# A change to a kernel

A Trainium2 kernel in raw Bass. Each change is traced through the code before it is run; then its result is given, and at the end why.

## The inputs

From the reference program:

~~~python
D_MODEL = 1024
BATCH = 1
SEQ = 512
DEPTH = 2
POOL_WIDTH = D_MODEL // 4
FOURIER_WIDTH = D_MODEL // 4
ATTN_WIDTH = D_MODEL // 2
POOL_WINDOWS = (2, 4, 8, 16)
N_POOL_GROUPS = len(POOL_WINDOWS)
POOL_GROUP_DIM = POOL_WIDTH // N_POOL_GROUPS
N_FOURIER_GROUPS = 4
FOURIER_GROUP_DIM = FOURIER_WIDTH // N_FOURIER_GROUPS
ATTN_HEADS = 4
ATTN_HEAD_DIM = ATTN_WIDTH // (2 * ATTN_HEADS)
ATTN_V_DIM = 2 * ATTN_HEAD_DIM
Q_BLOCK = 128
D_FF = 2816
IN_COLS = POOL_WIDTH + FOURIER_WIDTH + 3 * ATTN_WIDTH
NORM_EPS = 1e-6
HEAD_DIM = 64
N_HEADS_MOBA = 6
N_HEADS_DIL = 6
N_HEADS_MEM = 4
D_MOBA = N_HEADS_MOBA * HEAD_DIM
D_DIL = N_HEADS_DIL * HEAD_DIM
D_MEM = N_HEADS_MEM * HEAD_DIM
D_MIX = D_MOBA + D_DIL + D_MEM
D_IN = 4 * D_MOBA + 4 * D_DIL + 2 * D_MEM
N_MEM = 256
MOBA_BLOCK = 256
MOBA_TOPK = 3
MOBA_Q_CHUNK = 32
DIL_PATTERNS = ((128, 1), (512, 4), (2048, 16))
ROPE_THETA = 10000.0
EPS = 1e-6
_drawn_inputs = setup_inputs
def setup_inputs(seed=0):
    out = dict(first_inputs(seed))
    for name, value in second_inputs(seed + 1).items():
        if name != "x":
            out[name + "_2"] = value
    return out
def setup_inputs(seed=0):
    import zlib
    import numpy as np
    out = dict(_drawn_inputs(seed))
    spreads = {}
    factors = {'mem_2': 2.718, 'norm_g_2': 8.0, 'mem_norm_g_2': 8.0, 'qk_g_2': 8.0}
    for name, (base, spread) in spreads.items():
        noise = np.random.default_rng([zlib.crc32(name.encode()), seed]).standard_normal(out[name].shape)
        drawn = base * np.exp(spread * noise) if base else spread * noise
        out[name] = __import__('jax').numpy.asarray(drawn.astype(out[name].dtype))
    for name, factor in factors.items():
        out[name] = (out[name] * factor).astype(out[name].dtype)
    return out
~~~

## The kernel

This version passes the check below. Parts that the changes do not touch are left out, as marked.

~~~python
from contextlib import ExitStack
import math
import numpy as np
import concourse.bass as bass
from concourse import mybir
F32 = mybir.dt.float32
F32R = mybir.dt.float32r
ALU = mybir.AluOpType
ACT = mybir.ActivationFunctionType
AX_X = mybir.AxisListType.X
P = 128
D = 1024
T = 512
KB = D // P
TB = T // P
LAYERS = 2
FF = 2816
FB = FF // P
PANEL = 2048
LO_PARTS = 4
EPS = 1e-6
MASKED = -1e30
UP_PANELS = FB
DOWN_PANELS = FB // 2
FFN_PANELS = UP_PANELS + DOWN_PANELS
MIX_PANELS = 12
OUT_PANELS = 4
LAYER1_PANELS = 2 * FFN_PANELS + MIX_PANELS + OUT_PANELS
GROUPS = 8
LAYER2_PANELS = 2 * GROUPS + OUT_PANELS
BASE2 = LAYERS * LAYER1_PANELS
ALL_PANELS = BASE2 + LAYERS * LAYER2_PANELS
SPARE_PANELS = 2
DOWN_ORDER = [4, 5, 6, 7, 0, 1, 2, 3]
DONE_ORDER = [0, 1, 4, 6, 7, 5, 2, 3]
SUM_BANK = 4
HEADS1 = 4
UNITS1 = HEADS1 * TB
SLOPES = [2.0 ** (-8.0 * (i + 1) / HEADS1) for i in range(HEADS1)]
PAD = 8
WINDOWS = (2, 4, 8, 16)
TOE = 2 * T - P
G_FFN1, G_MIX, G_FFN2, G_POOL, G_HEAD, G_KEEP, G_LAM, NV1 = 0, 8, 16, 24, 26, 30, 31, 32
G_NORM, G_MEM, G_QK, NV2 = 0, 8, 16, 32
C_ID, C_MEAN, C_HALF, C_HEAD = range(4)
NC = 4 * P + 1
MIX_ORDER = (
    [("a", c, 0) for c in range(2)]
    + [("f", c, 1 if c else None) for c in range(2)]
    + [("q", c, 2 + c // 2 if c % 2 else None) for c in range(4)]
    + [("fc", t, 4 if t == 3 else None) for t in range(4)]
    + [("k", c, 5 + c // 2 if c % 2 else None) for c in range(4)]
    + [("v", t, 8 if t == 3 else None) for t in range(4)]
    + [("yf", c, 10 if c else None) for c in range(2)]
    + [("pool", c, None) for c in range(2)]
    + [("four", c, 11 if c else None) for c in range(2)]
)
BEFORE1 = 20
MIX_UNITS = [(kind, c, i % 4 if i < BEFORE1 else 2 + c, ends) for i, (kind, c, ends) in enumerate(MIX_ORDER)]
FILL_STEPS = {5: 20, 7: 21, 8: 22, 9: 23, 10: 24, 11: 25}
WHOLE = ("q", "k", "v")
NORMED = ("a", "f")
NU = len(MIX_UNITS)
NORMED_BEFORE = [sum(u[0] in NORMED for u in MIX_UNITS[:i]) for i in range(NU + 1)]
SPLIT_BEFORE = [sum(u[0] not in WHOLE for u in MIX_UNITS[:i]) for i in range(NU + 1)]
READY_BEFORE = [sum(u[3] is None for u in MIX_UNITS[:i]) for i in range(NU + 1)]
READY1 = READY_BEFORE[NU]
STEPS = 8
MEM_UNITS = 2 * TB
GROUP_PAIRS = GROUPS - 2
UNITS2 = MEM_UNITS + GROUP_PAIRS * TB
class Stage:
    def __init__(self, l, gi, branch):
        self.l, self.gi, self.branch = l, gi, branch
        self.memory = branch is None
        self.last = gi == GROUPS - 1
        if self.memory:
            self.every, self.widths = 1, [256] * MEM_UNITS
            self.u0, self.outs0 = UNITS2 * l, GROUPS * l
        else:
            self.every, self.widths = 2, [P * (b + 1) for b in range(TB)]
            self.u0 = UNITS2 * l + MEM_UNITS + TB * (gi - 2)
            self.outs0 = GROUPS * l + gi
LAG_ATT = 1
LAG_TR = 2
LAG_OUT = 3
LAG_Y = 4
Y_ORDER = [6, 7, 0, 1, 2, 3, 4, 5]
def lagged(here, before, s, lag):
    i = s - lag
    stage = here if i >= 0 else before
    i %= STEPS
    if stage is None or s - lag >= STEPS or i % stage.every:
        return None
    return stage, i // stage.every
def ends_group(u):
    return u % TB == TB - 1
def run_stages(l, step, producer, last=None, tail=None):
    before = None
    for gi in range(1, GROUPS):
        here = Stage(l, gi, None if gi == 1 else (gi - 2) // 3)
        produce = producer(l, gi) if gi + 1 < GROUPS else last
        for s in range(STEPS):
            step(here, before, s, produce)
        before = here
    for s in range(LAG_Y):
        step(None, before, s, tail)
# ... lines 108 to 145 left out
def build(nc, x, mem, stream, vecs1, vecs2, final_g, lamv, consts, dist, masks, recip, rope, out):
    ctx = ExitStack()
    with ctx:
        def sb(name, shape, dt=F32, stack=ctx):
            return stack.enter_context(nc.sbuf_tensor(name, shape, dt))
        def sem(name):
            return ctx.enter_context(nc.semaphore(name))
# ... lines 153 to 159 left out
        v1_all = sb("v1_all", [P, LAYERS * NV1])
# ... lines 161 to 169 left out
        ms = sb("ms", [P, 2, T])
        guess = sb("guess", [P, 2, T])
        newt = sb("newt", [P, 2, T])
        hraw = sb("hraw", [P, 2, T])
# ... lines 174 to 179 left out
        eps = cst[:, NC - 1:NC]
        def const(i):
            return cst[:, i * P:(i + 1) * P]
# ... lines 183 to 186 left out
        first = ExitStack()
# ... lines 188 to 192 left out
        q_sb = sb("q_sb", [P, HEADS1, T], F32, mix)
# ... lines 194 to 201 left out
        bias = sb("bias", [P, 2, TOE], F32, mix)
# ... lines 203 to 231 left out
        ps = ctx.enter_context(nc.psum_tensor("ps", [P, 8, 512], F32))
# ... lines 233 to 264 left out
        unit_lo = sem("unit_lo")
        pooled = sem("pooled")
        bias_ready = sem("bias_ready")
        s_scores = sem("s_scores")
        s_max = sem("s_max")
        s_exp = sem("s_exp")
        s_att = sem("s_att")
        s_tr = sem("s_tr")
        s_thi = sem("s_thi")
        s_o = sem("s_o")
        s_osq = sem("s_osq")
        s_osum = sem("s_osum")
        s_oguess = sem("s_oguess")
        s_y = sem("s_y")
        mem_sq = sem("mem_sq")
        mem_sum = sem("mem_sum")
        mem_guess = sem("mem_guess")
        mem_normed = sem("mem_normed")
        memh_ready = sem("memh_ready")
        chunk_ready = sem("chunk_ready")
        hn_in = sem("hn_in")
        hn_mm = sem("hn_mm")
        hn_ms = sem("hn_ms")
        hn_rot = sem("hn_rot")
        xs_ready = sem("xs_ready")
# ... lines 290 to 306 left out
        def _(sp):
            for s in range(2):
                sp.dma_start(raw[:, s, :], stream[s]).then_inc(raw_ready[s], 16)
            with sp.Fori(1, BASE2 // 2 + 1) as i:
                for s in range(2):
                    sp.wait_ge(lo_split, LO_PARTS * (2 * i + s - 1))
                    sp.dma_start(raw[:, bass.ds(s, 1), :],
                                 stream[bass.ds(2 * i + s, 1)].rearrange("a p n -> p a n")
                                 ).then_inc(raw_ready[s], 16)
            def turn(l, gi, j):
                rot = 12 * l + 2 * (gi - 2) + j
                sp.wait_ge(xs_ready, rot + 1)
                if rot:
                    sp.wait_ge(hn_rot, rot)
                for i in range(4):
                    o, n = 32 * i, 32 * (i ^ 1)
                    sp.dma_start(hraw[o:o + 32, 1, :], xs[n:n + 32, j, :]).then_inc(turned, 16)
            for p in range(BASE2 + 2, ALL_PANELS + SPARE_PANELS):
                sp.wait_ge(lo_split, LO_PARTS * (p - 1))
                sp.dma_start(raw[:, p % 2, :], stream[p]).then_inc(raw_ready[p % 2], 16)
                l, at = divmod(p - BASE2, LAYER2_PANELS)
                if at % 2 and 2 <= (at - 3) // 2 < GROUPS and l < LAYERS:
                    for j in range(2):
                        turn(l, (at - 3) // 2, j)
            for i in range(KB):
                sp.wait_ge(x_ready, 8 * (3 * LAYERS + LAYERS) + DONE_ORDER.index(i) + 1)
                sp.dma_start(out[:, i, :], x_sb[:, i, :]).then_inc(stored, 16)
            sp.wait_ge(stored, 16 * KB)
        @block.gpsimd
        def _(gp):
            with gp.Fori(0, (ALL_PANELS + SPARE_PANELS) // 2) as i:
                for s in range(2):
                    for part in range(LO_PARTS):
                        if part % 2 == 0:
                            gp.wait_ge(hi_split, 4 * i + 2 * s + part // 2 + 1)
                        c = slice(PANEL // LO_PARTS * part, PANEL // LO_PARTS * (part + 1))
                        gp.tensor_tensor(w_lo[:, s, c], raw[:, s, c], w_hi[:, s, c].bitcast(F32),
                                         ALU.subtract).then_inc(lo_split, 1)
        @block.tensor
        def _(pe):
            def three(dst, l_hi, l_lo, r_hi, r_lo, first, last):
                pe.matmul(dst, l_hi, r_hi, start=first, stop=False)
                pe.matmul(dst, l_hi, r_lo, start=False, stop=False)
                return pe.matmul(dst, l_lo, r_hi, start=False, stop=last)
            def panel(p):
                pe.wait_ge(lo_split, LO_PARTS * (p + 1))
            def part(p, q):
                pe.wait_ge(lo_split, LO_PARTS * p + q + 1)
# ... lines 355 to 368 left out
            def up(p, c, s):
                panel(p)
                w = [t[:, s, :].rearrange("p (k g n) -> p k g n", k=KB, g=2) for t in (w_hi, w_lo)]
                for k in range(KB):
                    for g in range(2):
                        mm = three(ps[:, 2 * (c % 2) + g, :], w[0][:, k, g, :], w[1][:, k, g, :],
                                   h_hi[:, k, :], h_lo[:, k, :], k == 0, k == KB - 1)
                mm.then_inc(panel_done, 1)
            def down(p, d, s, F, first=False, last=False):
                panel(p)
                w = [t[:, s, :].rearrange("p (f n) -> p f n", f=2) for t in (w_hi, w_lo)]
# ... lines 380 to 392 left out
                def two_up(i):
                    for c in range(2):
                        pe.wait_ge(gate_up_out, FB * F + 2 * i + c - 1)
                        up(p0 + 2 * i + c, c, (odd + c) % 2)
# ... lines 397 to 423 left out
            def project(j, g, s, k, i):
                w = [t[:, s, :].rearrange("p (k g n) -> p k g n", k=KB, g=2) for t in (w_hi, w_lo)]
                return three(ps[:, DONE_ORDER[2 * j + g], :], w[0][:, k, g, :], w[1][:, k, g, :],
                             h_hi[:, k, :], h_lo[:, k, :], i == 0, i == KB - 1)
            def mixer1(l, n, p0):
                lo0 = NU * l
                def finish(i, mm):
                    mm.then_inc(unit_ready if MIX_UNITS[i][3] is None else panel_done, 1)
                def free_bank(i):
                    pe.wait_ge(unit_lo, lo0 + i - 3)
                def feature_major(i, j):
                    w = [t[:, (j + 1) % 2, :].rearrange("p (k g n) -> p k g n", k=KB, g=2) for t in (w_hi, w_lo)]
                    for g in range(2):
                        if i + g >= 4:
                            free_bank(i + g)
                        for k in range(KB):
                            if g == 0 and k % 2 == 0:
                                part(p0 + j, k // 2)
                            mm = three(ps[:, MIX_UNITS[i + g][2], :], w[0][:, k, g, :], w[1][:, k, g, :],
                                       h_hi[:, k, :], h_lo[:, k, :], k == 0, k == KB - 1)
                        finish(i + g, mm)
                    return i + 2
# ... lines 446 to 481 left out
                def yf(p, e, c, ts):
                    w = [t[:, e, :].rearrange("p (t n) -> p t n", t=TB) for t in (w_hi, w_lo)]
                    s = slice(256 * c + P * e, 256 * c + P * e + P)
                    for t in ts:
                        if c == 0:
                            part(p, t)
                        mm = three(ps[:, 2 + c, :], fc_hi[:, t, s], fc_lo[:, t, s],
                                   w[0][:, t, :], w[1][:, t, :], e == 0 and t == 0, e == 1 and t == TB - 1)
                    return mm
                def fill(s):
                    if s < 8:
                        e, c, ts = s // 4, s // 2 % 2, range(2 * (s % 2), 2 * (s % 2) + 2)
                        mm = yf(p0 + 9 + e, e, c, ts)
                        if s == 3:
                            mm.then_inc(panel_done, 1)
                    elif s < 10:
                        c = s - 8
                        if c == 0:
                            part(p0 + 11, 1)
                        pe.wait_ge(unit_lo, lo0 + 21 + c)
                        pe.wait_ge(pooled, 2 * l + c + 1)
                        w = slice(512 + P * c, 512 + P * c + P)
                        mm = three(ps[:, 2 + c, :], w_hi[:, 0, w], w_lo[:, 0, w],
                                   m_hi[:, c, :], m_lo[:, c, :], True, True)
                    elif s < 12:
                        c = s - 10
                        pe.wait_ge(unit_lo, lo0 + 23 + c)
                        for k in range(2):
                            w = slice(256 * k + P * c, 256 * k + P * c + P)
                            mm = three(ps[:, 2 + c, :], w_hi[:, 0, w], w_lo[:, 0, w],
                                       f_hi[:, k, :], f_lo[:, k, :], k == 0, k == 1)
                    elif s >= UNITS1:
                        if s == UNITS1:
                            panel(p0 + MIX_PANELS)
                            pe.wait_ge(s_max, u0 + UNITS1)
                            pe.wait_ge(unit_lo, lo0 + NU)
                        for k in range(s - UNITS1, KB - 1 if s == UNITS1 + 5 else s - UNITS1 + 1):
                            if k >= 4:
                                pe.wait_ge(s_y, HEADS1 * l + k - 3)
                            for g in range(2):
                                project(0, g, 1, k, k)
                        if s == UNITS1 + 5:
                            panel(p0 + MIX_PANELS + 1)
                            for g in range(2):
                                if g:
                                    pe.wait_ge(s_oguess, HEADS1 * (l + 1))
                                for k in range(KB - 1):
                                    project(1, g, 0, k, k)
                    if s in FILL_STEPS:
                        finish(FILL_STEPS[s], mm)
                pe.wait_ge(unit_lo, lo0 + BEFORE1)
                u0 = UNITS1 * l
                for s in range(UNITS1 + 6):
                    if s < UNITS1:
                        h, b = units1[s]
                        if s >= 1:
                            pe.wait_ge(s_max, u0 + s)
                        for j in range(2):
                            r, c = slice(64 * j, 64 * j + 64), slice(P * b, P * b + P)
                            mm = pe.matmul(ps[:, j, :], q_sb[r, h, c], k_sb[r, h, :], start=True, stop=True)
                        mm.then_inc(s_scores, 1)
                    if 3 <= s <= UNITS1 + 2:
                        u = s - 3
                        pe.wait_ge(s_att, u0 + u + 1)
                        if u >= 2:
                            pe.wait_ge(s_thi, u0 + u - 1)
                        for kb in range(TB):
                            mm = pe.transpose(ps[:, 4 + u % 2, P * kb:P * kb + P],
                                              att1[:, u % 2, P * kb:P * kb + P], const(C_ID))
                        mm.then_inc(s_tr, 1)
                    if s >= 5 and (s - 5) % 2 == 1 and s - 5 < UNITS1:
                        h, b = units1[s - 5]
                        pe.wait_ge(s_thi, u0 + s - 4)
                        if h and b == 1:
                            pe.wait_ge(s_oguess, HEADS1 * l + h)
                        q = slice(P * (b - 1), P * (b + 1))
                        for kb in range(TB):
                            c = slice(P * h, P * h + P)
                            mm = pe.matmul(ps[:, 6 + h % 2, q], v_sb[:, kb, c], at_sb[:, kb, q],
                                           start=kb == 0, stop=kb == TB - 1)
                        mm.then_inc(s_o, 1)
                    if s >= 6 and (s - 6) % TB == TB - 1 and s - 6 < UNITS1:
                        h = (s - 6) // TB
                        pe.wait_ge(s_osq, HEADS1 * l + h + 1)
                        if h:
                            pe.wait_ge(s_y, HEADS1 * l + h)
                        pe.matmul(ps[:, 7 - h % 2, :], const(C_HEAD), sq[:, 0, :],
                                  start=True, stop=True).then_inc(s_osum, 1)
                    fill(s)
                project_out(p0 + MIX_PANELS, 1, lambda k: pe.wait_ge(s_y, HEADS1 * l + k - 3),
                            begun=(KB - 1, KB - 1, 0, 0))
            def chunk_slices(s):
                return [t[:, s, :].rearrange("p (k g n) -> p k g n", k=KB, g=2) for t in (w_hi, w_lo)]
            def mem_chunk(c, p, act_hi, act_lo, width):
                w = chunk_slices(c // 2)
                for k in range(KB):
                    if c % 2 == 0 and k % 2 == 0:
                        part(p + c // 2, k // 2)
                    mm = three(ps[:, c, 0:width], w[0][:, k, c % 2, :], w[1][:, k, c % 2, :],
                               act_hi[:, k, :], act_lo[:, k, :], k == 0, k == KB - 1)
                mm.then_inc(panel_done if c % 2 else chunk_ready, 1)
            def head_mean(G, j, width):
                pe.wait_ge(hn_in, 2 * G + j + 1)
                pe.matmul(ps[:, 5 + 2 * j, 0:width], const(C_HALF), sq[:, j, 0:width],
                          start=True, stop=True).then_inc(hn_mm, 1)
            def scores(stage, u):
                b, w = u % TB, slice(0, stage.widths[u])
                c = slice(P * b, P * b + P)
                for h in range(2):
                    r = slice(64 * h, 64 * h + 64)
                    if stage.memory:
                        q, k = mq[r, u // TB, c], km[r, u // TB, w]
                    else:
                        q, k = qk[r, 0, c], qk[r, 1, w]
                    mm = pe.matmul(ps[:, h, w], q, k, start=True, stop=True)
                return mm
            def outputs(stage, u):
                kbs = 2 if stage.memory else TB
                for kb in range(kbs):
                    for h in range(2):
                        r = slice(64 * h, 64 * h + 64)
                        if stage.memory:
                            c, v = slice(0, T), vm[:, kb, u // TB, h, r]
                        else:
                            c, v = slice(P * kb, T), vp[:, kb, h, r]
                        mm = pe.matmul(ps[r, 5, c], v, pt[:, h, kb, c], start=kb == 0, stop=kb == kbs - 1)
                return mm
# ... lines 609 to 654 left out
            def pieces(p, c, bank, ks):
                w = chunk_slices(p % 2)
                for k in ks:
                    if c == 0 and k % 2 == 0:
                        part(p, k // 2)
                    mm = three(ps[:, bank, :], w[0][:, k, c, :], w[1][:, k, c, :],
                               h_hi[:, k, :], h_lo[:, k, :], k == 0, k == KB - 1)
                if KB - 1 in ks:
                    mm.then_inc(panel_done if c else chunk_ready, 1)
            def producer(l, gi):
                base = BASE2 + LAYER2_PANELS * l
                G = GROUPS * l + gi + 1
# ... lines 667 to 671 left out
                def mean(j):
                    pe.matmul(ps[:, 7, :], const(C_HALF), sq[:, j, :], start=True, stop=True).then_inc(hn_mm, 1)
# ... lines 674 to 729 left out
                def tail(s):
                    if s > 3:
                        return
                    g = s // 2
                    if s == 0:
                        panel(p0 + 2 * GROUPS)
                        pe.wait_ge(t_max, UNITS2 * (l + 1))
                    for i in range(4) if s % 2 == 0 else range(4, KB - 1):
                        pe.wait_ge(y_ready, 8 * l + i + 1)
                        project(0, g, 0, Y_ORDER[i], i)
                def beside_last(s):
                    if s == 2:
                        panel(p0 + 2 * GROUPS + 1)
                    if s >= 2:
                        pe.wait_ge(y_ready, 8 * l + s - 1)
                        for g in range(2):
                            project(1, g, 1, Y_ORDER[s - 2], s - 2)
# ... lines 747 to 762 left out
        def _(act):
            def split(p, s):
                act.wait_ge(raw_ready[s], 8 * (p - s) + 16)
                for half in range(2):
                    c = slice(PANEL // 2 * half, PANEL // 2 * (half + 1))
                    act.activation(w_hi[:, s, c], raw[:, s, c], ACT.Copy).then_inc(hi_split, 1)
            def split_after(p, s):
                act.wait_ge(panel_done, p + 1)
                split(p + 2, s)
            def guesses(src, width, done):
                w = slice(0, width)
                act.activation(guess[:, 0, w], src, ACT.Abs_reciprocal_sqrt, bias=eps)
                act.activation(ms[:, 0, w], src, ACT.Identity, bias=eps)
                act.drain()
                act.activation(newt[:, 0, w], guess[:, 0, w], ACT.Square).then_inc(done, 1)
            def pair_guesses(width):
                w = slice(0, width)
                act.activation(guess[:, :, w], ms[:, :, w], ACT.Abs_reciprocal_sqrt)
                act.drain()
                act.activation(newt[:, :, w], guess[:, :, w], ACT.Square).then_inc(hn_guess, 1)
            def gain1(l, at):
                return v1_all[:, NV1 * l + at:NV1 * l + at + KB]
            def gained(n, gain, last_panel=None, odd=0, h_used=False):
                def square(i):
                    slot = (sq[:, 0, :], sq[:, 1, :], hraw[:, 0, :], hraw[:, 1, :],
                            ps[:, 4, :], ps[:, 6, :], ps[:, 7, :], ps[:, 5, :])[i]
                    act.activation(slot, x_sb[:, DONE_ORDER[i], :], ACT.Square).then_inc(square_ready, 1)
                def high(i):
                    m = DONE_ORDER[i]
                    act.activation(h_hi[:, m, :], x_sb[:, m, :], ACT.Copy,
                                   scale=gain[:, m:m + 1]).then_inc(h_hi_ready, 1)
# ... lines 794 to 809 left out
            def gained2(n, gain, last_panel, h_used):
                def square(i):
                    act.activation(y[:, i, :], x_sb[:, DONE_ORDER[i], :], ACT.Square).then_inc(square_ready, 1)
                def high(i):
                    m = DONE_ORDER[i]
                    act.activation(h_hi[:, m, :], x_sb[:, m, :], ACT.Copy,
                                   scale=gain[:, m:m + 1]).then_inc(h_hi_ready, 1)
# ... lines 817 to 827 left out
            def feed_forward(F, p0, odd, before_two=False):
                def two_silu(i):
                    for e in range(2):
                        split_after(p0 + 2 * i + e, (odd + e) % 2)
                        act.wait_ge(gate_in, FB * F + 2 * i + e + 1)
                        act.activation(hraw[:, e, :], hraw[:, e, :], ACT.Silu).then_inc(silu_ready, 1)
                if F == 0:
                    two_silu(0)
                    act.wait_ge(in_two, 16)
                    act.activation(mem_sqs[:], mem_sb[:], ACT.Square).then_inc(mem_sq, 1)
                    two_silu(1)
                    two_silu(2)
# ... lines 840 to 842 left out
                    act.drain()
                    act.activation(newt[:, 1, 0:256], guess[:, 1, 0:256], ACT.Square).then_inc(mem_guess, 1)
                with act.Fori(3 if F == 0 else 0, FB // 2) as i:
                    two_silu(i)
# ... lines 847 to 853 left out
            def mixer1(l, p0):
                act.dma_start(dist_sb[:], dist).then_inc(in_mix, 16)
                act.dma_start(rec_sb[:].rearrange("p a n -> p (a n)"), recip).then_inc(in_mix, 16)
                def unit_high(i):
# ... lines 858 to 862 left out
                    else:
                        act.wait_ge(panel_done, p0 + ends + 1)
                    src, scale = hraw[:, i % 2, :] if kind in NORMED else ps[:, bank, :], 1.0
                    if kind == "a":
                        dst = apad[:, c, PAD:PAD + T]
# ... lines 868 to 873 left out
                    else:
                        dst, scale = h_hi[:, c, :], gain1(l, G_POOL)[:, c:c + 1]
                    act.activation(dst, src, ACT.Copy, scale=scale).then_inc(unit_hi, 1)
                for i in range(BEFORE1):
                    kind, c, bank, ends = MIX_UNITS[i]
                    if (kind, c) == ("v", 0):
                        split_after(p0 + 7, 0)
                    if ends is not None and (kind, c) != ("a", 1):
                        split_after(p0 + ends, (ends + 1) % 2)
                    if kind not in WHOLE:
                        unit_high(i)
                def head_bias(h):
                    if h >= 2:
                        act.wait_ge(s_max, UNITS1 * l + TB * (h - 1))
                    act.activation(bias[:, h % 2, :], dist_sb[:], ACT.Copy, scale=-SLOPES[h]).then_inc(bias_ready, 1)
                u0 = UNITS1 * l
                act.wait_ge(in_mix, 32 * l + 32)
                head_bias(0)
                act.wait_ge(unit_lo, NU * l + BEFORE1)
                for s in range(UNITS1 + 7):
                    if s - 1 in FILL_STEPS:
                        unit_high(FILL_STEPS[s - 1])
                    if s >= 6 and (s - 6) % TB == TB - 1 and s - 6 < UNITS1:
                        h = (s - 6) // TB
                        act.wait_ge(s_o, 2 * (HEADS1 * l + h + 1))
                        act.activation(sq[:, 0, :], ps[:, 6 + h % 2, :], ACT.Square).then_inc(s_osq, 1)
                    if s >= 7 and (s - 7) % TB == TB - 1 and s - 7 < UNITS1:
                        h = (s - 7) // TB
                        act.wait_ge(s_osum, HEADS1 * l + h + 1)
                        guesses(ps[:, 7 - h % 2, :], T, s_oguess)
                    if s < UNITS1:
                        act.wait_ge(s_max, u0 + s + 1)
                        for j in range(2):
                            ins = act.activation(prob1[:, s % 2, j, :], prob1[:, s % 2, j, :], ACT.Exp,
                                                 bias=nmx[:, s % 2, j:j + 1], accum_out=ssum[:, s % 2, j:j + 1])
                        ins.then_inc(s_exp, 1)
                        if s % TB == 0 and s // TB + 1 < HEADS1:
                            head_bias(s // TB + 1)
                    if 3 <= s <= UNITS1 + 2:
                        u = s - 3
                        h, b = units1[u]
                        act.wait_ge(s_tr, u0 + u + 1)
                        if b % 2 == 0 and h:
                            act.wait_ge(s_o, 2 * (HEADS1 * l + h) - 1 + b // 2)
                        act.activation(at_sb[:, :, P * b:P * b + P],
                                       ps[:, 4 + u % 2, :].rearrange("p (k n) -> p k n", k=TB),
                                       ACT.Copy).then_inc(s_thi, 1)
                    if s - 1 in FILL_STEPS:
                        ends = MIX_UNITS[FILL_STEPS[s - 1]][3]
                        if ends is not None:
                            split_after(p0 + ends, (ends + 1) % 2)
                    if s == 4:
                        split_after(p0 + 9, 0)
                for j in range(OUT_PANELS - 1):
                    split_after(p0 + MIX_PANELS + j, (j + 1) % 2)
            def head_norm_in(j, bank, width, gain):
                w = slice(0, width)
                g = v2_all[:, bass.ds(gain, 1)]
                act.activation(xs[:, j, w], ps[:, bank, w], ACT.Copy, scale=g)
                act.activation(sq[:, j, w], ps[:, bank, w], ACT.Square).then_inc(hn_in, 1)
            def mean_square(i, j, bank, width):
                w = slice(0, width)
                act.wait_ge(hn_mm, i + 1)
                act.activation(ms[:, j, w], ps[:, bank, w], ACT.Identity, bias=eps).then_inc(hn_ms, 1)
            def query_out(l, gi):
                G = GROUPS * l + gi
                act.wait_ge(chunk_ready, 2 * G + 1)
                act.activation(sq[:, 0, :], ps[:, 6, :], ACT.Square).then_inc(hn_in, 1)
                act.wait_ge(hn_out, G)
                act.activation(xs[:, 0, :], ps[:, 6, :], ACT.Copy,
                               scale=v2_all[:, bass.ds(NV2 * l + G_QK + 2 * gi, 1)]).then_inc(xs_ready, 1)
            def key_out(l, gi):
                p = BASE2 + LAYER2_PANELS * l + 2 * gi
                act.wait_ge(panel_done, p + 1)
                act.activation(xs[:, 1, :], ps[:, 4, :], ACT.Copy,
                               scale=v2_all[:, bass.ds(NV2 * l + G_QK + 2 * gi + 1, 1)]).then_inc(xs_ready, 1)
                act.activation(sq[:, 1, :], ps[:, 4, :], ACT.Square).then_inc(hn_in, 1)
                split(p + 2, 0)
            def second_split(l, gi):
                p = BASE2 + LAYER2_PANELS * l + 2 * gi + 1
                act.wait_ge(panel_done, p + 1)
                split(p + 2, 1)
            def attention_step(here, before, s, produce):
# ... lines 957 to 960 left out
                if unit:
# ... lines 962 to 968 left out
                    else:
                        src = ps[:, 2:4, 0:P * kbs].rearrange("p h (k n) -> p h k n", k=kbs)
                    act.activation(pt[:, :, 0:kbs, P * b:P * b + P], src, ACT.Copy).then_inc(t_thi, 1)
                unit = lagged(here, before, s, LAG_ATT)
                if unit and not unit[0].memory:
# ... lines 974 to 1015 left out
            def producer(l, gi):
                return None
            def stack2(l):
# ... lines 1019 to 1031 left out
                act.wait_ge(panel_done, p0 + 2)
                act.activation(hraw[:, 1, 0:256], ps[:, 3, 0:256], ACT.Copy).then_inc(v_in, 1)
                split(p0 + 3, 1)
                mean_square(2 * g0, 0, 5, 256)
# ... lines 1036 to 1044 left out
                act.drain()
                act.activation(y[:, 2:4 - l, :], att2[:, n, :], ACT.Square).then_inc(scale_guess, 1)
                act.wait_ge(panel_done, p0 + 3)
                head_norm_in(1, 1, T, qk + 3)
# ... lines 1049 to 1063 left out
            def load_memory():
                act.dma_start(memn[:].rearrange("p k n -> p (k n)"), mem).then_inc(in_two, 16)
            act.dma_start(x_sb[:].rearrange("p k n -> p (k n)"), x).then_inc(in_x, 16)
            for dst, src in ((cst, consts), (v1_all, vecs1), (v2_all, vecs2), (fin_g, final_g)):
                act.dma_start(dst[:], src).then_inc(in_small, 16)
            act.dma_start(hraw[0:64, 1, 0:8], lamv).then_inc(in_small, 16)
            act.dma_start(mem_sb[:].rearrange("p k n -> p (k n)"), mem).then_inc(in_two, 16)
            for s in range(2):
                split(s, s)
            act.wait_ge(lam_mm, 1)
            act.activation(hraw[:, 1, 8:12], ps[:, 7, 0:4], ACT.Exp).then_inc(lam_exp, 1)
            act.wait_ge(in_small, 16 * 5)
            act.wait_ge(gains_ready, 1)
# ... lines 1077 to 1080 left out
                feed_forward(2 * l, p0, 0)
                gained(3 * l + 1, gain1(l, G_MIX), p0 + FFN_PANELS - 1, 0)
                mixer1(l, p0 + FFN_PANELS)
                gained(3 * l + 2, gain1(l, G_FFN2), p2 - 1, 0, True)
                feed_forward(2 * l + 1, p2, 1, l + 1 == LAYERS)
                if l + 1 < LAYERS:
                    gained(3 * l + 3, gain1(l + 1, G_FFN1), p2 + FFN_PANELS - 1, 1)
            for l in range(LAYERS):
                stack2(l)
        @block.vector
        def _(dve):
            rstd = guess[:, 0, :]
            def newton(width, slots=1):
                at = (slice(None), slice(0, slots), slice(0, width))
                dve.scalar_tensor_tensor(out=newt[at], in0=ms[at], scalar=0.5, in1=newt[at], op0=ALU.mult, op1=ALU.mult)
                dve.drain()
                dve.scalar_tensor_tensor(out=guess[at], in0=newt[at], scalar=1.5, in1=guess[at],
                                         op0=ALU.subtract, op1=ALU.mult, reverse0=True)
                dve.drain()
            def remainder(dst, src, hi):
                return dve.tensor_tensor(dst, src, hi.bitcast(F32), ALU.subtract)
            def low(n, i, gain):
                m = DONE_ORDER[i]
                dve.wait_ge(h_hi_ready, 8 * n + i + 1)
                dve.scalar_tensor_tensor(out=h_lo[:, m, :], in0=x_sb[:, m, :], scalar=gain[:, m:m + 1],
                                         in1=h_hi[:, m, :].bitcast(F32), op0=ALU.mult,
                                         op1=ALU.subtract).then_inc(h_ready, 1)
            def add_squares(n):
                dve.wait_ge(square_ready, 8 * n + KB)
                dve.tensor_tensor(sq[:], ps[:, 4:6, :], sq[:], ALU.add)
                dve.tensor_tensor(ps[:, 6:8, :], ps[:, 6:8, :], hraw[:], ALU.add)
                dve.drain()
                dve.tensor_tensor(sq[:, 0, :], ps[:, 6, :], sq[:, 0, :], ALU.add)
                dve.tensor_tensor(ps[:, 7, :], ps[:, 7, :], sq[:, 1, :], ALU.add)
                dve.drain()
                dve.tensor_tensor(sq[:, 0, :], ps[:, 7, :], sq[:, 0, :], ALU.add).then_inc(square_sum, 1)
            def add_squares2(n, weighted):
                def add(out, i, acc, w):
                    if w is None:
                        return dve.tensor_tensor(out, y[:, i, :], acc, ALU.add)
                    return dve.scalar_tensor_tensor(out=out, in0=y[:, i, :], scalar=w, in1=acc,
                                                    op0=ALU.mult, op1=ALU.add)
# ... lines 1123 to 1135 left out
            def update(done, scale, n=None, gain=None, lag=1):
                for i in range(KB + lag):
                    if i < KB:
                        m = DONE_ORDER[i]
                        dve.wait_ge(*done(i))
                        dve.scalar_tensor_tensor(out=x_sb[:, m, :], in0=ps[:, m, :], scalar=scale, in1=x_sb[:, m, :],
                                                 op0=ALU.mult, op1=ALU.add).then_inc(x_ready, 1)
                    if n is not None and 0 <= i - lag < KB:
                        low(n, i - lag, gain)
                if n is not None and n < 3 * LAYERS:
                    add_squares(n)
            def feed_forward(n, F, p0, o0, next_n, next_gain):
                dve.wait_ge(guess_ready, n + 1)
                newton(T)
                def two_gated(i):
                    for e in range(2):
                        dve.wait_ge(panel_done, p0 + 2 * i + e + 1)
                        c = bass.ds(2 * i + e, 1)
                        dve.tensor_tensor(hraw[:, e, :], ps[:, 2 * e, :], rstd, ALU.mult).then_inc(gate_in, 1)
                        dve.tensor_tensor(sq[:, e, :], ps[:, 2 * e + 1, :], rstd, ALU.mult).then_inc(gate_up_out, 1)
                        dve.drain()
                        dve.wait_ge(silu_ready, FB * F + 2 * i + e + 1)
# ... lines 1158 to 1192 left out
            def project_out(p0, o0, next_n=None, next_gain=None):
                update(lambda i: (panel_done, p0 + i // 2 + 1) if i % 2 else (out_ready, o0 + i // 2 + 1),
                       1.0, next_n, next_gain, KB)
            def pool_block(l, c):
# ... lines 1197 to 1220 left out
                dve.drain()
                remainder(m_lo[:, c, :], hraw[:, c, :], m_hi[:, c, :]).then_inc(pooled, 1)
            def mixer1(l, n, p0):
                dve.wait_ge(guess_ready, n + 1)
# ... lines 1225 to 1229 left out
                def unit_done(i):
                    kind, c, bank, ends = MIX_UNITS[i]
                    if ends is None:
                        dve.wait_ge(unit_ready, READY1 * l + READY_BEFORE[i + 1])
                    else:
                        dve.wait_ge(panel_done, p0 + ends + 1)
                def unit_whole(i):
                    kind, c, bank, ends = MIX_UNITS[i]
                    src = ps[:, bank, :]
                    unit_done(i)
                    if kind == "v":
                        ins = dve.tensor_scalar(v_sb[:, c, :], src, tok_rstd[:, c:c + 1], None, ALU.mult)
                    else:
                        ins = dve.scalar_tensor_tensor(out=(q_sb if kind == "q" else k_sb)[:, c, :], in0=src,
                                                       scalar=0.125 if kind == "q" else 1.0,
                                                       in1=rstd, op0=ALU.mult, op1=ALU.mult)
                    ins.then_inc(unit_lo, 1)
                def unit_low(i):
                    kind, c, bank, ends = MIX_UNITS[i]
                    src = ps[:, bank, :]
                    if kind in NORMED:
                        unit_done(i)
                        src = hraw[:, i % 2, :]
                        dve.scalar_tensor_tensor(out=src, in0=ps[:, bank, :], scalar=1.0, in1=rstd,
                                                 op0=ALU.mult, op1=ALU.mult).then_inc(unit_in, 1)
                        dve.drain()
                    dve.wait_ge(unit_hi, SPLIT_BEFORE[NU] * l + SPLIT_BEFORE[i + 1])
                    if kind == "a":
                        ins = dve.memset(tick[:], 0.0)
                    elif kind in ("f", "yf"):
                        ins = remainder(f_lo[:, c, :], src, f_hi[:, c, :])
                    elif kind == "fc":
                        ins = remainder(fc_lo[:, c, :], src, fc_hi[:, c, :])
                    elif kind == "four":
                        ins = remainder(h_lo[:, 2 + c, :], src, h_hi[:, 2 + c, :])
                    else:
                        ins = dve.scalar_tensor_tensor(out=h_lo[:, c, :], in0=src,
                                                       scalar=v1_all[:, NV1 * l + G_POOL + c:NV1 * l + G_POOL + c + 1],
                                                       in1=h_hi[:, c, :].bitcast(F32), op0=ALU.mult, op1=ALU.subtract)
                    ins.then_inc(unit_lo, 1)
# ... lines 1270 to 1282 left out
                for s in range(UNITS1 + 8):
                    if s < UNITS1:
                        h, b = units1[s]
                        dve.wait_ge(s_scores, u0 + s + 1)
                        if b == 0:
                            dve.wait_ge(bias_ready, HEADS1 * l + h + 1)
                        if s >= 2:
                            dve.wait_ge(s_att, u0 + s - 1)
                        dve.memset(tick[:], 0.0)
                        for j in range(2):
                            dve.tensor_tensor_reduce(prob1[:, s % 2, j, :], ps[:, j, :],
                                                     bias[:, h % 2, T - P - P * b:2 * T - P - P * b],
                                                     1.0, -3e38, ALU.add, ALU.max, mx[:, s % 2, j:j + 1])
                        dve.drain()
                        dve.tensor_scalar(nmx[:, s % 2, :], mx[:, s % 2, :], -1.0, None, ALU.mult).then_inc(s_max, 1)
                    if 1 <= s <= UNITS1:
                        u = s - 1
                        dve.wait_ge(s_exp, u0 + u + 1)
                        if u >= 2:
                            dve.wait_ge(s_tr, u0 + u - 1)
                        dve.reciprocal(rsum[:, u % 2, :], ssum[:, u % 2, :])
                        dve.drain()
                        dve.tensor_scalar(att1[:, u % 2, :], prob1[:, u % 2, 0, :], rsum[:, u % 2, 0:1], None, ALU.mult)
                        dve.tensor_tensor(rsum[:, u % 2, 1:2], rsum[:, u % 2, 1:2], nlam_all[:, l:l + 1], ALU.mult)
                        dve.drain()
                        dve.scalar_tensor_tensor(out=att1[:, u % 2, :], in0=prob1[:, u % 2, 1, :],
                                                 scalar=rsum[:, u % 2, 1:2], in1=att1[:, u % 2, :],
                                                 op0=ALU.mult, op1=ALU.add).then_inc(s_att, 1)
                    if s - 1 in FILL_STEPS:
                        unit_low(FILL_STEPS[s - 1])
                    if s >= 8 and (s - 8) % TB == TB - 1 and s - 8 < UNITS1:
                        h = (s - 8) // TB
                        dve.wait_ge(s_oguess, HEADS1 * l + h + 1)
                        newton(T)
                        dve.scalar_tensor_tensor(out=hraw[:, 0, :], in0=ps[:, 6 + h % 2, :], scalar=v1_all[:, NV1 * l + G_HEAD + h:NV1 * l + G_HEAD + h + 1],
                                                 in1=rstd, op0=ALU.mult, op1=ALU.mult)
                        dve.drain()
                        dve.tensor_copy(h_hi[:, 4 + h, :], hraw[:, 0, :])
                        dve.drain()
                        remainder(h_lo[:, 4 + h, :], hraw[:, 0, :], h_hi[:, 4 + h, :]).then_inc(s_y, 1)
                project_out(p0 + MIX_PANELS, 18 * l + KB - 1, n + 1, v1_all[:, NV1 * l + G_FFN2:NV1 * l + G_FFN2 + KB])
            def head_root(G, width):
                dve.wait_ge(hn_guess, G + 1)
                newton(width, 2)
            def head_norm(width, scales, dst):
                w = slice(0, width)
                for j in range(2):
                    ins = dve.scalar_tensor_tensor(out=dst[:, j, w], in0=xs[:, j, w], scalar=scales[j],
                                                   in1=guess[:, j, w], op0=ALU.mult, op1=ALU.mult)
                ins.then_inc(hn_out, 1)
            def attention_step(here, before, s, produce):
# ... lines 1334 to 1353 left out
                if here and s == 4 and not here.last:
                    G = GROUPS * here.l + here.gi + 1
# ... lines 1356 to 1386 left out
            def head_ms(i, j, bank):
                dve.wait_ge(hn_mm, i + 1)
                dve.tensor_tensor(ms[:, j, :], ps[:, bank, :], eps2[:], ALU.add).then_inc(hn_ms, 1)
            def producer(l, gi):
                G = GROUPS * l + gi + 1
                p_gv = BASE2 + LAYER2_PANELS * l + 2 * (gi + 1) + 1
                more = gi + 2 < GROUPS
                def rotate(j):
                    dve.wait_ge(turned, 64 * (12 * l + 2 * (gi - 1) + j + 1))
                    dve.tensor_tensor(xs[:, j, :], xs[:, j, :], rope_sb[:, 0, :], ALU.mult)
                    dve.tensor_tensor(hraw[:, 1, :], hraw[:, 1, :], rope_sb[:, 1, :], ALU.mult)
                    dve.drain()
                    dve.tensor_tensor(xs[:, j, :], xs[:, j, :], hraw[:, 1, :], ALU.add).then_inc(hn_rot, 1)
                def step(s):
                    if s == 1:
# ... lines 1402 to 1408 left out
                    if s == (4 if more else STEPS - 1):
                        dve.wait_ge(panel_done, p_gv + 1)
                        dve.tensor_tensor(hraw[:, 0, :], ps[:, 4, :], scale2[:], ALU.mult).then_inc(v_in, 1)
                    if s == 5:
                        head_root(G, T)
                return step
            def memory_norm(l):
                for k in range(KB):
                    g = v2_all[:, bass.ds(NV2 * l + G_MEM + k, 1)]
                    dve.tensor_scalar(mh_hi[:, k, :], memn[:, k, :], g, None, ALU.mult)
                    dve.drain()
                    dve.scalar_tensor_tensor(out=mh_lo[:, k, :], in0=memn[:, k, :], scalar=g,
                                             in1=mh_hi[:, k, :].bitcast(F32), op0=ALU.mult,
                                             op1=ALU.subtract).then_inc(memh_ready, 1)
# ... lines 1423 to 1455 left out
                def split_y(i):
                    k = Y_ORDER[i]
                    dve.drain()
                    if i == 0:
                        dve.wait_ge(panel_done, p0 + 2 * GROUPS)
                    dve.tensor_copy(h_hi[:, k, :], y[:, k, :])
                    dve.drain()
                    remainder(h_lo[:, k, :], y[:, k, :], h_hi[:, k, :]).then_inc(y_ready, 1)
                def beside_last(s):
                    if s >= 1:
                        split_y(s - 1)
# ... lines 1467 to 1478 left out
            dve.drain()
            dve.tensor_tensor(hraw[0:64, 0, 0:4], hraw[0:64, 1, 0:4], hraw[0:64, 1, 4:8], ALU.mult).then_inc(lam_in, 1)
            dve.wait_ge(lam_exp, 1)
            e = hraw[:, 1, 8:12].rearrange("p (l n) -> p l n", l=LAYERS)
# ... lines 1483 to 1510 left out
def blocks(w, cols):
    r, n = w.shape
    return w.reshape(r // P, P, n // cols, cols).transpose(2, 1, 0, 3).reshape(n // cols, P, -1)
def weight_stream(inp, const):
    out = np.zeros((ALL_PANELS + SPARE_PANELS, P, PANEL), np.float32)
    at = 0
    def put(panels):
        nonlocal at
        out[at:at + len(panels), :, :panels.shape[2]] = panels
        at += len(panels)
    def feed_forward(gate, up, down):
        both = np.stack([gate.reshape(D, FB, P), up.reshape(D, FB, P)], 2).reshape(D, 2 * FF)
        put(blocks(both, 2 * P))
        put(down.reshape(DOWN_PANELS, 2, P, D).transpose(0, 2, 1, 3).reshape(DOWN_PANELS, P, PANEL))
    def out_blocks(w):
        put(blocks(w.reshape(D, KB, P)[:, DONE_ORDER].reshape(D, D), 2 * P))
# ... lines 1527 to 1553 left out
def columns(v):
    return v.reshape(-1, P).T
def kernel(**inputs):
# ... lines 1557 to 1581 left out
    args = [nc.dram_tensor(f"in_{k}", a.shape, mybir.dt.from_np(a.dtype), kind="ExternalInput").ap()
            for k, a in arrays.items()]
    args.append(nc.dram_tensor("out_x", (P, KB, T), F32, kind="ExternalOutput").ap())
# ... lines 1585 to 1590 left out
~~~

## The check

Each version is built for the chip and then run in the instruction-level simulator with its race detector on. The run must end, and the outputs must be finite and agree with the reference within bounds. A version can fail by a data race, a semaphore race, a deadlock, NaN or inf, wrong values, a read of memory that it has not written, or a refusal by the build. The simulator fills memory that was never written with NaN and refuses most reads of bytes that still belong to an earlier tile.

## Change 1, to the kernel above

~~~diff
--- before.py
+++ after.py
@@ -58,6 +58,7 @@
 BEFORE1 = 20
 MIX_UNITS = [(kind, c, i % 4 if i < BEFORE1 else 2 + c, ends) for i, (kind, c, ends) in enumerate(MIX_ORDER)]
 FILL_STEPS = {5: 20, 7: 21, 8: 22, 9: 23, 10: 24, 11: 25}
+NORM_STEPS = {UNITS1 + 1: 0, UNITS1 + 2: 1, UNITS1 + 4: 2, UNITS1 + 7: 3}
 WHOLE = ("q", "k", "v")
 NORMED = ("a", "f")
 NU = len(MIX_UNITS)
@@ -274,6 +275,8 @@
         s_o = sem("s_o")
         s_osq = sem("s_osq")
         s_osum = sem("s_osum")
+        s_oms = sem("s_oms")
+        s_oraw = sem("s_oraw")
         s_oguess = sem("s_oguess")
         s_y = sem("s_y")
         mem_sq = sem("mem_sq")
@@ -524,7 +527,7 @@
                             panel(p0 + MIX_PANELS + 1)
                             for g in range(2):
                                 if g:
-                                    pe.wait_ge(s_oguess, HEADS1 * (l + 1))
+                                    pe.wait_ge(s_oms, HEADS1 * (l + 1))
                                 for k in range(KB - 1):
                                     project(1, g, 0, k, k)
                     if s in FILL_STEPS:
@@ -553,7 +556,7 @@
                         h, b = units1[s - 5]
                         pe.wait_ge(s_thi, u0 + s - 4)
                         if h and b == 1:
-                            pe.wait_ge(s_oguess, HEADS1 * l + h)
+                            pe.wait_ge(s_oms, HEADS1 * l + h)
                         q = slice(P * (b - 1), P * (b + 1))
                         for kb in range(TB):
                             c = slice(P * h, P * h + P)
@@ -564,7 +567,7 @@
                         h = (s - 6) // TB
                         pe.wait_ge(s_osq, HEADS1 * l + h + 1)
                         if h:
-                            pe.wait_ge(s_y, HEADS1 * l + h)
+                            pe.wait_ge(s_oraw, (HEADS1 - 1) * l + h)
                         pe.matmul(ps[:, 7 - h % 2, :], const(C_HEAD), sq[:, 0, :],
                                   start=True, stop=True).then_inc(s_osum, 1)
                     fill(s)
@@ -886,6 +889,11 @@
                     if h >= 2:
                         act.wait_ge(s_max, UNITS1 * l + TB * (h - 1))
                     act.activation(bias[:, h % 2, :], dist_sb[:], ACT.Copy, scale=-SLOPES[h]).then_inc(bias_ready, 1)
+                def head_guess(h):
+                    act.drain()
+                    act.activation(guess[:, h % 2, :], ms[:, h % 2, :], ACT.Abs_reciprocal_sqrt)
+                    act.drain()
+                    act.activation(newt[:, h % 2, :], guess[:, h % 2, :], ACT.Square).then_inc(s_oguess, 1)
                 u0 = UNITS1 * l
                 act.wait_ge(in_mix, 32 * l + 32)
                 head_bias(0)
@@ -900,7 +908,11 @@
                     if s >= 7 and (s - 7) % TB == TB - 1 and s - 7 < UNITS1:
                         h = (s - 7) // TB
                         act.wait_ge(s_osum, HEADS1 * l + h + 1)
-                        guesses(ps[:, 7 - h % 2, :], T, s_oguess)
+                        if h >= 2:
+                            act.wait_ge(s_y, HEADS1 * l + h - 1)
+                        act.activation(ms[:, h % 2, :], ps[:, 7 - h % 2, :], ACT.Identity, bias=eps).then_inc(s_oms, 1)
+                        if h >= 2 and s > UNITS1 + 2:
+                            head_guess(h)
                     if s < UNITS1:
                         act.wait_ge(s_max, u0 + s + 1)
                         for j in range(2):
@@ -918,6 +930,11 @@
                         act.activation(at_sb[:, :, P * b:P * b + P],
                                        ps[:, 4 + u % 2, :].rearrange("p (k n) -> p k n", k=TB),
                                        ACT.Copy).then_inc(s_thi, 1)
+                    if s == UNITS1:
+                        head_guess(0)
+                        head_guess(1)
+                    if s == UNITS1 + 2:
+                        head_guess(2)
                     if s - 1 in FILL_STEPS:
                         ends = MIX_UNITS[FILL_STEPS[s - 1]][3]
                         if ends is not None:
@@ -1090,8 +1107,8 @@
         @block.vector
         def _(dve):
             rstd = guess[:, 0, :]
-            def newton(width, slots=1):
-                at = (slice(None), slice(0, slots), slice(0, width))
+            def newton(width, slots=1, first=0):
+                at = (slice(None), slice(first, first + slots), slice(0, width))
                 dve.scalar_tensor_tensor(out=newt[at], in0=ms[at], scalar=0.5, in1=newt[at], op0=ALU.mult, op1=ALU.mult)
                 dve.drain()
                 dve.scalar_tensor_tensor(out=guess[at], in0=newt[at], scalar=1.5, in1=guess[at],
@@ -1310,12 +1327,17 @@
                                                  op0=ALU.mult, op1=ALU.add).then_inc(s_att, 1)
                     if s - 1 in FILL_STEPS:
                         unit_low(FILL_STEPS[s - 1])
-                    if s >= 8 and (s - 8) % TB == TB - 1 and s - 8 < UNITS1:
-                        h = (s - 8) // TB
+                    if s >= 6 and (s - 6) % TB == TB - 1 and s - 6 < UNITS1 - TB:
+                        h = (s - 6) // TB
+                        dve.wait_ge(s_o, 2 * (HEADS1 * l + h + 1))
+                        dve.tensor_copy(q_sb[:, h, :], ps[:, 6 + h % 2, :]).then_inc(s_oraw, 1)
+                    if s in NORM_STEPS:
+                        h = NORM_STEPS[s]
                         dve.wait_ge(s_oguess, HEADS1 * l + h + 1)
-                        newton(T)
-                        dve.scalar_tensor_tensor(out=hraw[:, 0, :], in0=ps[:, 6 + h % 2, :], scalar=v1_all[:, NV1 * l + G_HEAD + h:NV1 * l + G_HEAD + h + 1],
-                                                 in1=rstd, op0=ALU.mult, op1=ALU.mult)
+                        newton(T, first=h % 2)
+                        src = q_sb[:, h, :] if h < HEADS1 - 1 else ps[:, 6 + h % 2, :]
+                        dve.scalar_tensor_tensor(out=hraw[:, 0, :], in0=src, scalar=v1_all[:, NV1 * l + G_HEAD + h:NV1 * l + G_HEAD + h + 1],
+                                                 in1=guess[:, h % 2, :], op0=ALU.mult, op1=ALU.mult)
                         dve.drain()
                         dve.tensor_copy(h_hi[:, 4 + h, :], hraw[:, 0, :])
                         dve.drain()
~~~

### Trace

1. Hunks in order.
- NORM_STEPS = {17: 0, 18: 1, 20: 2, 23: 3}, since UNITS1 = 16.
- Two new semaphores, s_oms and s_oraw.
- PE fill at s = 21: the wait before group g = 1 (bank 6) moves from s_oguess to s_oms.
- PE outputs at b == 1: the wait before bank 6 + h%2 moves from s_oguess to s_oms.
- PE head sum: the wait on s_y becomes s_oraw >= 3l + h.
- ACT: new `head_guess(h)` on guess, ms and newt slot h%2.
- ACT at s = 10, 14, 18, 22: writes ms slot h%2 and increments s_oms; guesses move to s = 16, 18 and 22.
- `newton` gains `first`.
- DVE: copies bank 6 + h%2 into q_sb[:, h] at s = 9, 13, 17; the norm moves to NORM_STEPS and reads q_sb, or PSUM for head 3.

2. Counts. The copy condition `s >= 6 and (s - 6) % TB == TB - 1 and s - 6 < UNITS1 - TB` gives s = 9, 13, 17 for h = 0, 1, 2, so s_oraw grows by 3 per layer. That agrees with `(HEADS1 - 1) * l + h`. ACT raises s_oms at s = 10, 14, 18, 22, four per layer. s_oguess comes from head_guess(0) and (1) at s = 16, (2) at s = 18, and (3) at s = 22 because 22 > 18. For h = 2 at s = 18 the test `s > UNITS1 + 2` is false, so there is no double increment. The DVE loop runs to s = 23 and includes every NORM_STEPS key. All totals match.

3. PSUM banks 6 and 7. Does a matmul overwrite something still wanted?
- Head 0 output goes to bank 6 and sum 0 to bank 7.
- Head 1 output goes to bank 7 at s = 10, behind s_oms >= 4l+1, so sum 0 has been read.
- Sum 1 goes to bank 6 at s = 13, behind s_oraw >= 3l+1 (head 0 copied) and s_osq >= 4l+2 (ACT's earlier square of bank 6 finished too).
- Head 2 output goes to bank 6 at s = 14, behind s_oms 2.
- Sum 2 goes to bank 7 at s = 17, behind s_oraw 2.
- Head 3 output goes to bank 7 at s = 18, behind s_oms 3.
- Sum 3 goes to bank 6 at s = 21, behind s_oraw 3.
- project(1, 1) writes bank DONE_ORDER[3] = 6, behind s_oms 4(l+1).
Head 3's raw output stays in bank 7 until its norm. Part of project_out is left out, but its k = 7 piece is given the s_y wait for head 3, as before. No overwrite appears.

4. q_sb reuse. Are the query bytes still needed? Head 0's scores run at PE s = 0..3 and the copy waits `s_o >= 2 * (HEADS1 * l + h + 1)`, which PE raises at s = 8. PE matmuls complete in program order, so the scores reads are over. For head 2 the scores run at s = 8..11 and the copy waits for s_o 6, raised at s = 16. The next layer's q units are written by DVE itself, after the norms. Printed code shows q_sb as F32 with T columns, so each shape fits.

5. Same-engine order on DVE. The Trainium skill warns that the VectorE pipeline flush does not make a read-after-write safe. Head 2's copy is at s = 17 and its read at s = 20, with the drains of the norms at 17 and 18 between. Heads 0 and 1 have even more drains between. `newton` ends with a drain before guess is read. hraw slot 0 is read by `remainder` at s = 17 and rewritten at s = 18 only after newton's drains. Nothing is open here.

6. ms, guess and newt slots. Can ACT overwrite a slot still in use? ms slot 0 for head 2 is written after `s_y >= 4l+1`, so head 0's norm is over. Slot 1 for head 3 waits for 4l+2. guess and newt are written after those ms writes in ACT order. Within ACT, ms to guess and guess to newt each have a drain. Is rstd, which is guess slot 0, still wanted when head_guess(0) runs? Of the mixer's units only "a", "f", q and k use it in the printed code, and ACT waited for `unit_lo >= NU * l + BEFORE1`. Part of pool_block is left out; should it use slot 1 as scratch, PE waits for pooled at s = 9 before any later sum, and ACT's first slot 1 write at s = 14 follows s_osum 2. That orders them.

7. Deadlock, first trips. DVE s = 9 needs s_o 2, raised by PE at s = 8 ahead of fill(8); that needs s_thi 4, from ACT s = 6. ACT s = 9 squares after s_o 2, PE s = 9 sums, ACT s = 10 raises s_oms 1, and PE s = 10 proceeds. Middle: PE s = 13 needs s_osq 2 (start of ACT s = 13) and s_oraw 1 (DVE s = 9).

8. Deadlock, last trips. ACT s = 16 guesses heads 0 and 1 without waiting on anything later. DVE s = 17 copies head 2 (s_o 6, PE s = 16), then norms head 0 and gives s_y 1. ACT s = 18 needs s_osum 3 (PE s = 17) and s_y 1, and gives s_oms 3. PE s = 18 proceeds; its transposes of u = 15 come before that wait in program order. DVE s = 18 gives s_y 2. ACT s = 18 ends with head_guess(2), and DVE s = 20 gives s_y 3. PE s = 20 needs s_y 1; PE s = 21 first issues sum 3, then needs s_y 2 and 3, then s_oms 4. ACT s = 22 needs s_osum 4, already issued, and s_y 2. head_guess(3) frees DVE s = 23. No cycle. With l = 1 the offsets 4, 3 and 16 shift together.

9. Simultaneous readers. ACT at s = 9 does `act.activation(sq[:, 0, :], ps[:, 6 + h % 2, :], ACT.Square)` after s_o 2, and DVE at s = 9 does `dve.tensor_copy(q_sb[:, h, :], ps[:, 6 + h % 2, :])` after the same count. Nothing orders the two reads of one bank. The PSUM page of the Trainium skill says reads against reads collide on silicon and return wrong data. Is that a failure of the check? The bytes are only read, so no value depends on order and an ordinary conflict of a write with another access is absent. A detector that counts reader pairs on a bank would report it at head 0 of layer 0. The printed text does not settle whether it counts them. This remains the one real exposure.

10. Values. q_sb[:, h] holds the same fp32 numbers the bank held. Identity with bias eps, Abs_reciprocal_sqrt of ms, then Square, compute what `guesses` computed, and newton uses slot h%2 throughout. The result matches. ACT reads of SBUF ms and the DVE PSUM-to-SBUF copy are legal operands, and the head 3 norm has only one PSUM tensor input.

11. Weighing. Semaphore counts, bank reuse, slot reuse and progress all close. The riskiest new access is the DVE copy of bank 6 + h%2: its overwrite hazard is closed by `pe.wait_ge(s_oraw, (HEADS1 - 1) * l + h)`, while its overlap with the ACT square is reader against reader and counts only if the detector treats shared bank reads as a conflict. The forecast is a pass, with a data race report as the main alternative.

Verdict before the run: it passes the check (chance of passing: 70 in 100).

### Result

The version failed with a data race.

~~~text
PsumBankConflict: PSUM bank conflict (core 0): DVE READ(ps) and the earlier Activation READ(ps) both use PSUM bank 6, partitions 0-31, and nothing orders them: the earlier instruction is Activation instruction #206 and engine DVE is only synchronized with Activation instructions through #205.
Prior Instruction I-8956 : ACT Activation wait:S[s_o]>=2 out=[dt.float32@sq_set:[[1024, 128], [1, 512]]] in=[dt.float32@ps_set+3072:[[4096, 128], [1, 512]], 0, 1, 0] func=ActivationFunctionType.Square  update:S[s_osq]++1
Current Instruction I-11082 : DVE TensorCopy wait:S[s_o]>=2 out=[dt.float32@q_sb_set:[[2048, 128], [1, 512]]] in=[dt.float32@ps_set+3072:[[4096, 128], [1, 512]]]  update:S[s_oraw]++1
~~~

## Trying a fix

Step 9 found this. Activation #206 is the square of bank 6 for head 0; DVE I-11082 is the `q_sb` copy. Both wait only for `s_o` >= 2, and DVE is ordered after Activation through #205. The copy must wait for `s_osq`, for all three copied heads.

~~~diff
--- before.py
+++ after.py
@@ -1330,5 +1330,5 @@
                     if s >= 6 and (s - 6) % TB == TB - 1 and s - 6 < UNITS1 - TB:
                         h = (s - 6) // TB
-                        dve.wait_ge(s_o, 2 * (HEADS1 * l + h + 1))
+                        dve.wait_ge(s_osq, HEADS1 * l + h + 1)
                         dve.tensor_copy(q_sb[:, h, :], ps[:, 6 + h % 2, :]).then_inc(s_oraw, 1)
                     if s in NORM_STEPS:
~~~

`s_osq` rises when the square completes, and that square waited for both `s_o` increments, so the copy stays ordered after the output matmuls too. Squares stand at ACT s = 9, 13, 17, and need nothing from the DVE copy of their own trip, so no cycle appears. Head 3's bank 7 read already follows its square through `s_oguess`. The main risk is a later conflict that this report hid, perhaps in a left-out line. Chance of passing: 88 in 100.

The patched version passed the check.

The run confirms that the patched version passes the check; it was not run on a chip. The patch cures the fault: each copied head now follows its own square by one changed wait. It gives up only the overlap of the two reads of one bank, and every part of the change stays. The printed lines show no other place to mend.

## Why change 1 failed

The rule is in the message and in the Trainium skill's PSUM page: two engines that use one bank and 32-partition quadrant at the same time collide, reads against reads included. The page adds that the run ends with error 1004 and that colliding readers mostly get wrong data.

Before the change, DVE read a head's output from its bank only after s_oguess, which ACT raises after its square; that wait ordered the two readers. A chip would be harmed whenever the two reads overlap; no chip run is shown.

The trace in hindsight. Step 9 found the exact pair and failed to convict it. It cited the page saying such reads return wrong data, and then argued "no value depends on order". That contradicts the cited page: colliding readers mostly get wrong data. The identical wait expressions, `2 * (HEADS1 * l + h + 1)`, on both engines left the two reads unordered, and with the page's rule that made a failure the likelier forecast.

Step 3 is incomplete: it tested only overwrites of banks 6 and 7, and never whether two readers overlap.

Step 10 says that `q_sb[:, h]` holds the same numbers the bank held. That is false for a chip on which the two reads overlap, because the copy can then take wrong values.

Step 11 repeats the error by ranking the overlap below a pass.

The counts of steps 2, 6 and 8 hold on recount. The patched version passed with the counts of steps 2 and 6 unchanged.

To carry over. When a change adds or moves a PSUM access, a read or a write, onto another engine, check that a semaphore orders it against every other engine's access to that bank and quadrant, reads included; two engines waiting on the same producer count are not ordered with each other by that wait.
